# A change to a kernel

A Trainium2 kernel in raw Bass. Each change is traced through the code before it is run; then its result is given, and at the end why.

## The inputs

From the reference program:

~~~python
D_MODEL = 1024
BATCH = 1
SEQ = 256
DEPTH = 1
HEAD_DIM = 128
HEADS_PER_GROUP = 4
DILATED_GROUPS = ((128, 1), (512, 4), (2048, 16))
N_GROUPS = 3
N_ATTN_HEADS = N_GROUPS * HEADS_PER_GROUP
ATTN_QKV_WIDTH = N_ATTN_HEADS * HEAD_DIM
ATTN_OUT_WIDTH = HEADS_PER_GROUP * HEAD_DIM
BAND_BLOCK = 128
LRU_WIDTH = D_MODEL
LRU_HEADS = 4
LRU_HEAD_DIM = LRU_WIDTH // LRU_HEADS
CONV_WIDTH = 4
LRU_C = 8.0
D_FF = 2816
REL_BUCKETS = 32
REL_MAX_DISTANCE = 2048
NORM_EPS = 1e-6
N_BRANCHES = 2
W_IN_COLS = 3 * ATTN_QKV_WIDTH + 2 * LRU_WIDTH + N_BRANCHES * D_MODEL
GRID_W = 64
CTX_LEN = 256
MIX_WIDTH = D_MODEL
RWKV_WIDTH = MIX_WIDTH // 2
HEAD_SIZE = 64
RWKV_HEADS = RWKV_WIDTH // HEAD_SIZE
FNET_WIDTH = MIX_WIDTH - RWKV_WIDTH
FNET_GROUPS = 8
FNET_GROUP_W = FNET_WIDTH // FNET_GROUPS
DECAY_LORA = 64
ICLR_LORA = 64
GATE_LORA = 128
N_DIR = 2
SHIFT_WIDTH = 3 * RWKV_WIDTH + N_DIR * (DECAY_LORA + ICLR_LORA + GATE_LORA)
IN_WIDTH = SHIFT_WIDTH + FNET_WIDTH
TOP_K = 4
def setup_inputs(seed=0):
    out = dict(first_inputs(seed))
    for name, value in second_inputs(seed + 1).items():
        if name != "x":
            out[name + "_2"] = value
    return out
def setup_inputs(seed=0):
    import zlib
    import numpy as np
    out = dict(_drawn_inputs(seed))
    spreads = {}
    factors = {'lru_b_x': 8.0,
     'lru_b_a': 8.0,
     'ffn2_norm_post': 3.153,
     'b_ada_2': 3.713,
     'w2_decay_2': 8.0,
     'a0_2': 3.046,
     'a2_iclr_2': 3.723,
     'r_k_2': 6.254,
     'k_k_2': 3.706,
     'k_a_2': 3.397,
     'gn_g_2': 8.0,
     'gn_b_2': 32.005,
     'b_fno_2': 26.88,
     'b_router_2': 26.603,
     'b1_2': 27.597,
     'b2_2': 8.0,
     'ln2_b_2': 2.806,
     'ln1_b_2': 2.717}
    for name, (base, spread) in spreads.items():
        noise = np.random.default_rng([zlib.crc32(name.encode()), seed]).standard_normal(out[name].shape)
        drawn = base * np.exp(spread * noise) if base else spread * noise
        out[name] = __import__('jax').numpy.asarray(drawn.astype(out[name].dtype))
    for name, factor in factors.items():
        out[name] = (out[name] * factor).astype(out[name].dtype)
    return out
~~~

## The kernel

This version passes the check below. Parts that the changes do not touch are left out, as marked.

~~~python
import math
from contextlib import ExitStack
import concourse.bass as bass
from concourse import mybir
import numpy as np
F32 = mybir.dt.float32
I32 = mybir.dt.int32
U32 = mybir.dt.uint32
ALU = mybir.AluOpType
ACT = mybir.ActivationFunctionType
AX = mybir.AxisListType.X
P = 128
D = 1024
KD = D // P
# ... lines 15 to 17 left out
FT = FF // P
HG = 4
NG = 3
NHD = NG * HG
DILATION = (1, 4, 16)
BAND = 128
EXT = 384
LH = 8
NEG = -1.0e30
CH = 64
HN = 64
RH = 8
RW = RH * HN
NE = 32
TOPK = 4
BS = 128
NBIG = 4
HALF = 64
MC = 16
CHUNK = 2048
RING = 8
SLOT = 3072
DECAY = math.exp(-0.5)
DEEP = 2.0 ** 0.25
LIMIT = 7.0
RMS_EPS, LN_EPS, GN_EPS = 1e-6, 1e-5, 64e-5
N_FFN1 = 0
N_WIN = N_FFN1 + FT
REC_BEFORE = 18
N_LRU = N_WIN + REC_BEFORE
N_ATT = N_WIN + 23 + 2
N_REC = N_ATT + 2
N_OUT = N_REC + 3
N_FFN2 = N_OUT + 3
N_ADA = N_FFN2 + 1
ADA = 16
N_IN2 = N_FFN2 + FT + ADA
N_MOE = N_IN2 + 8
def win_slot(i):
    return N_WIN + i + (2 if i >= REC_BEFORE else 0)
def ffn_slot(tag, j):
    return N_FFN1 + j if tag == "f1" else N_FFN2 + j + min(j, ADA)
IN2_TILES = (3, 3, 3, 3, 2, 2, 2, 2)
def expert_blocks():
    singles = [(2 + i,) for i in range(NBIG)]
    pairs = [(r, r + 1) for r in range(2 + NBIG, NE, 2)]
    res, pairs = [], [(0, 1)] + pairs
    for kind in "222122212212221222":
        res.append((singles if kind == "1" else pairs).pop(0))
    assert not singles and not pairs
    return res
BLOCKS = expert_blocks()
NBLK = len(BLOCKS)
CAPACITY = [HALF] * 2 + [BS] * NBIG + [HALF] * (NE - 2 - NBIG)
assert sorted(r for b in BLOCKS for r in b) == list(range(NE))
W1_AT, W2_AT, MTOT = [], [], 0
for _s in range(NBLK + 1):
    if _s < NBLK:
        W1_AT.append(MTOT)
        MTOT += KD * len(BLOCKS[_s])
    if _s:
        W2_AT.append(MTOT)
        MTOT += KD // 2 * len(BLOCKS[_s - 1])
def w1_chunk(s, k, a):
# ... lines 82 to 88 stand in the diff
                for a in range(len(BLOCKS[s])):
                    used[w1_chunk(s, k, a)] = len(used) + 1
        if s:
            for i in range(KD // 2 * len(BLOCKS[s - 1])):
# ... lines 93 to 104 stand in the diff
    r, c = i[:, None], i[None, :]
    same = (r // CH) == (c // CH)
    cols = {}
    cols["ident"] = np.eye(P)
    ic, jc = (i % CH)[:, None], np.arange(CH)[None, :]
    cols["ident64"] = ic == jc
    for d in (0, 1):
        before = (r < c) if d == 0 else (r > c)
        cols[f"cum_exc{d}"] = -DECAY / 2 * (same & before)
        cols[f"cum_inc{d}"] = -DECAY / 2 * (same & (before | (r == c)))
        cols[f"cum_rem{d}"] = -DECAY / 2 * (same & ~before & (r != c))
        total = [cols[f"cum_{n}{d}"].sum(0)[:, None] for n in ("exc", "inc", "rem")]
        cols[f"base{d}"] = np.concatenate([total[0], total[1], -total[1], total[2]], 1)
        before = (ic < jc) if d == 0 else (ic > jc)
        cols[f"pair{d}"] = np.concatenate([before, before | (ic == jc)], 1)
        after = (ic > jc) if d == 0 else (ic < jc)
        cols[f"first{d}"] = after & ((ic // 2) == (jc // 2))
    for b in (1, 2, 4, 8, 16, 32):
        cols[f"lev{b}"] = ((ic // (2 * b)) == (jc // (2 * b))) & ((ic // b) != (jc // b))
    cols["chunks"] = -DECAY / 2 * ((r // CH) == np.arange(2)[None, :])
    cols["base_all"] = np.full((P, 1), -DECAY / 2 * CH)
    k = np.arange(HN)
    ang = 2 * np.pi * np.outer(k, k) / HN
    z = np.zeros((HN, HN))
    blk = lambda m: np.block([[m, z], [z, m]])
    cols["dft_c"] = np.concatenate([blk(np.cos(ang)), blk(np.sin(ang))], 1) / np.sqrt(HN)
    t = np.arange(S)
    ang = 2 * np.pi * ((np.outer(t, t)) % S) / S
    for tt in range(TT):
        cols[f"dft_t{tt}"] = np.cos(ang[tt * P:(tt + 1) * P]) / np.sqrt(S)
        cols[f"dft_s{tt}"] = -np.sin(ang[tt * P:(tt + 1) * P]) / np.sqrt(S)
    cols["earlier"] = r < c
    cols["ones"] = np.ones((P, P))
    cols["slots"] = np.tile(1 + np.arange(3 * BS)[None], (P, 1))
    cols["count"] = np.tile(np.arange(NE)[None], (P, 1))
    e = np.arange(NE)
    key = (NE - 1 - e) + (e < 2) * 65536.0
    cols["key_row"] = np.tile(key[None], (P, 1))
    cols["key_col"] = np.tile(key, 4)[:, None]
    cols["expert"] = np.tile(e, 4)[:, None]
    cols["own"] = (np.arange(P) % NE)[:, None] == np.arange(2)[None]
    cols["room"] = np.tile(BS - np.array(CAPACITY)[None], (P, 1))
    names, at = {}, 0
    for n, a in cols.items():
        names[n] = (at, a.shape[1])
        at += a.shape[1]
    blob = np.concatenate([np.asarray(a, np.float64) for a in cols.values()], 1).astype(f)
    return names, blob
def bias_constants():
    buckets, far = 32, 2048
    dist = 255 - np.arange(EXT)
    half = buckets // 2
    nf = np.maximum(dist, 1).astype(np.float32)
    large = half + (np.log(nf / half) / math.log(far / half) * (buckets - half)).astype(np.int32)
    bucket = np.where(dist < half, dist, np.minimum(large, buckets - 1))
    hot = np.zeros((buckets, NG, EXT), np.float32)
    mask = np.full((1, NG, EXT), NEG, np.float32)
    for g, d in enumerate(DILATION):
        ok = (dist >= 0) & (dist % d == 0) & (dist <= BAND * d)
        hot[bucket[ok], g, np.nonzero(ok)[0]] = 1.0
        mask[0, g, ok] = 0.0
    return hot.reshape(buckets, NG * EXT), mask.reshape(1, NG * EXT)
CONST_AT, CONST_BLOB = shape_constants()
NCONST = CONST_BLOB.shape[1]
# ... lines 169 to 181 left out
SHARED = {
    "pe_1": (("cols_tp", 2), ("ext_mm", 12), ("qk", 16), ("v", 4), ("att_scores", 8), ("lru", 14), ("rec2", 9),
             ("attb", 6), ("recb", 5), ("ctx_tp", 4), ("gate_tp", 1), ("hT2_tp", 4), ("in2", 12), ("xcs_mm", 8), ("spec_mm", 4), ("fno_mm", 4),
             ("rw_tp1", 1), ("out2_1", 2), ("rw_tp0", 1), ("out2_0", 2), ("h2_tp1", 2), ("fold_mm", 1), ("logits1", 1), ("h2_tp0", 2), ("logits0", 1),
# ... lines 186 to 189 left out
    "dve_1": (("cols", 3), ("ext", 12), ("qk_out1", 12), ("v_out1", 4), ("att_scored", 8), ("decay8", 1),
              ("lru_gx", 8), ("lru_ratio", 8), ("recT", 1), ("att_merged", 8), ("rec_merged", 8),
              ("modT", 2), ("fold", 4), ("gate_rows", 1), ("hT2", 4), ("cmu", 3), ("x0", 2), ("lat_shift", 16), ("xhat", 2), ("h2T0d", 4), ("top", 1), ("mask", 1), ("ranked", 1),
              ("sel0", 1), ("perm", 1), ("xs0", 4), ("cnt", 1), ("GT", 1), ("rkT", 1), ("sorted", 1), ("b2g", 1), ("acc0", 2)),
# ... lines 194 to 209 left out
def build(nc, x, out):
    with ExitStack() as ctx:
        table = {}
        counted = {}
        def sems(name):
            name = EVENT.get(name, (name, 0))[0]
            if name not in table:
                table[name] = ctx.enter_context(nc.semaphore(name))
            return table[name]
# ... lines 219 to 225 left out
        def at(name, n):
            return sems(name), n + EVENT.get(name, (name, 0))[1]
# ... lines 228 to 246 left out
        def area(base, sizes, start=0, limit=None):
            res, pos = [], start
            for shape in sizes:
# ... lines 250 to 253 left out
                elif len(shape) == 4:
# ... lines 255 to 300 left out
        (acc, rk, gw, mask, lg, top, idxf, ek, idx, cnt, ids, perm, rks, gws, GT, rkT, keys, ccol, rank) = area(
# ... lines 302 to 304 left out
        idx, cnt, ids = idx.bitcast(U32), cnt.bitcast(I32), ids.bitcast(I32)
# ... lines 306 to 332 left out
        for i, name in enumerate(("lru_w_x", "lru_w_a")):
# ... lines 334 to 345 left out
        for i, n in enumerate(IN2_TILES):
            wide(N_IN2 + i, x["w_in_2"][0], c0 * P, n * P, KD)
            c0 += n
        landed_at, per_slot = {}, [0] * RING
        for n in range(N_MOE):
            per_slot[n % RING] += 16 * len(loads[n])
            landed_at[n] = per_slot[n % RING]
        def landed(e, n):
            e.wait_ge(*at(f"w_landed{n % RING}", landed_at[n]))
        def send(e, n):
# ... lines 356 to 360 left out
            for dst, src in loads[n]:
                e.dma_start(dst, src).then_inc(sems(f"w_landed{n % RING}"), 16)
# ... lines 363 to 367 left out
        def half(nh):
            return slice(nh * 512, (nh + 1) * 512)
# ... lines 370 to 499 left out
        def ffn_down_pe(pe, tag, n, j, tiles=(0, 1)):
# ... lines 501 to 508 left out
            elif j == FT - 1:
# ... lines 510 to 546 left out
        def tiles_of(n0, widths):
            res, i, short = [], 0, 0
            for s, w in enumerate(widths):
# ... lines 550 to 578 left out
        def bias_pe(pe, i):
            if 0 <= i < NHD:
# ... lines 581 to 583 left out
                elif i == 0:
# ... lines 585 to 602 left out
        def setup_pool(p):
# ... lines 604 to 607 left out
            src = bass.AP(shear, P - 1, [[EXT - 1, P], [P * EXT, NHD], [1, S]])
# ... lines 609 to 750 left out
        def rec_pe(pe):
            for i in range(EARLY, NREC):
                if i - 4 >= LH:
                    pe.wait_ge(*at("gate_out", i - 4 - LH + 1))
                elif i - 4 >= EARLY:
# ... lines 756 to 758 left out
            for gi in range(2):
# ... lines 760 to 762 left out
                for o in range(LH):
# ... lines 764 to 766 left out
                    elif i >= 4:
# ... lines 768 to 780 left out
            for n, tiles in ((N_ATT, 6), (N_ATT + 1, 2)):
                def freed(i):
                    if i < 2:
                        pe.wait_ge(*at("gate_out2", i + 7))
                    elif i < 4:
# ... lines 786 to 1059 left out
        def gate_rows_pe(pe):
            pe.wait_ge(*at("modT", 2))
            for i, t in enumerate((16, 40)):
# ... lines 1063 to 1115 left out
        def in2_pe(pe):
# ... lines 1117 to 1125 left out
            for s, tiles in enumerate(IN2_TILES):
# ... lines 1127 to 1172 left out
        def in2_dve(d):
            for i, (m, s_) in enumerate(((-1.0, 1.0), (0.25, 0.0), (0.5, 0.0))):
# ... lines 1175 to 1240 left out
        VISITS = []
# ... lines 1242 to 1248 left out
        CHUNKS = [slice(c * CH, (c + 1) * CH) for c in range(2)]
# ... lines 1250 to 1260 left out
        def head(q, b):
            h_ = 2 * q + b
            return slice(h_ * HN, (h_ + 1) * HN)
# ... lines 1264 to 1268 left out
        def evacuated(e, sec, g):
            groups = GROUPS[sec][:g + 1]
            if groups[-1][1] == 1:
                e.wait_ge(*at("tok_k", TOK_K[sec] + sum(what == 1 for _, what in groups)))
            else:
                e.wait_ge(*at("tok_a", TOK_A[sec] + sum(what != 1 for _, what in groups)))
        def section_pe(pe, sec):
# ... lines 1276 to 1278 left out
            for g, (i, what) in enumerate(GROUPS[sec]):
# ... lines 1280 to 1282 left out
                if what == "g":
                    _, dr, tl = VISITS[4 + i]
# ... lines 1285 to 1292 left out
        def section_act(a, sec):
            nb = SPREAD[sec]
            for g, (i, what) in enumerate(GROUPS[sec]):
# ... lines 1296 to 1299 left out
        def section_dve(d, sec):
            nb = SPREAD[sec]
            for g, (i, what) in enumerate(GROUPS[sec]):
# ... lines 1303 to 1331 left out
        def decay_pe(pe, v):
            sec, dr, tl = VISITS[v]
            c0 = sec * S + tl * P
            dl = slice(dr * HN, (dr + 1) * HN)
# ... lines 1336 to 1338 left out
            elif v:
# ... lines 1340 to 1367 left out
        def with_rows(pe, v, columns):
            ar, wd = AR[v % 2], 2 if lat(v) else 1
            for q in range(HP):
                for b in range(2):
                    for c in range(2):
                        hb = slice(b * HN, (b + 1) * HN)
# ... lines 1374 to 1376 left out
        def products_pe(pe, v):
# ... lines 1378 to 1381 left out
            for q in range(HP):
                for b in range(2):
                    for c in range(2):
                        hb = slice(b * HN, (b + 1) * HN)
# ... lines 1386 to 1391 left out
        def known_pe(pe, v):
            sec, _, tl = VISITS[v]
# ... lines 1394 to 1414 left out
        def level_t_pe(pe, v, l):
            n = NL * v + l
            for g in range(2):
# ... lines 1418 to 1421 left out
                elif l == 0:
# ... lines 1423 to 1442 left out
        def gains_pe(pe, v):
            sec, _, tl = VISITS[v]
# ... lines 1445 to 1449 left out
            for q, b in PAIRS:
                for c, rows_ in enumerate(CHUNKS):
                    pe.matmul(ps[CHUNKS[b], 2 + c, q * HN:(q + 1) * HN], WU[rows_, HP * b + q, 0:HN], bk[rows_, 0, head(q, b)], start=True, stop=True)
            for q, b in PAIRS:
                o = slice((HP + q) * HN, (HP + q + 1) * HN)
                for c, rows_ in enumerate(CHUNKS):
                    pe.matmul(ps[CHUNKS[b], 2 + c, o], bk[rows_, 0, head(q, b)], WU[rows_, HP * b + q, HN:2 * HN],
                              start=(q == 0), stop=False, skip_group_check=True)
                for c, rows_ in enumerate(CHUNKS):
# ... lines 1459 to 1461 left out
        def queries_pe(pe, v):
            for q, b in PAIRS:
                for c, rows_ in enumerate(CHUNKS):
# ... lines 1465 to 1467 left out
        def within_pe(pe, v):
            sec, _, tl = VISITS[v]
            V, mb, mk = tokv(sec, tl, 2), MbT[v % 2], MkT[v % 2]
            pe.wait_ge(*at("Q_mm", v - 3))
            for q, b in PAIRS:
                s_, o = HP * b + q, slice((HP + q) * HN, (HP + q + 1) * HN)
# ... lines 1474 to 1478 left out
        def step_pe(pe, v, i):
# ... lines 1480 to 1487 left out
            o = [slice((HP + q) * HN, (HP + q + 1) * HN) for q in range(HP)]
            if lat(v):
                for q, b in PAIRS:
                    hb = slice(b * HN, (b + 1) * HN)
# ... lines 1492 to 1495 left out
            for q, b in PAIRS if (v, i) != (NV - 1, 1) else ():
                hb = slice(b * HN, (b + 1) * HN)
# ... lines 1498 to 1752 left out
        def level_dve(d, v, l):
            for g in range(2):
                d.wait_ge(*at("T_mm", 2 * (NL * v + l) + g + 1))
                hq = slice(HP * g, HP * (g + 1))
# ... lines 1757 to 1766 left out
        def local_dve(d, v):
            dr = VISITS[v][1]
            d.wait_ge(*at("FG_mm", v + 1))
            for c in (0, 1) if dr == 0 else (1, 0):
                hq = slice(HP * c, HP * (c + 1))
# ... lines 1772 to 1817 left out
        def output_last_dve(d, v):
# ... lines 1819 to 1827 left out
            tt(rw[:, tl, :], rw[:, tl, :], y0, ALU.add).then_inc(*up("v_end"))
            d.wait_ge(*now("v_end"))
# ... lines 1830 to 1838 left out
        def output_dve(d, v):
# ... lines 1840 to 1846 left out
            if v < 6:
                tt(rw[:, tl, :], y0, gt[v - 4], ALU.mult).then_inc(*up("v_end"))
            else:
                tt(y0, y0, gt[v - 4], ALU.mult).then_inc(*up("dve_own"))
                d.wait_ge(*now("dve_own"))
                tt(rw[:, tl, :], rw[:, tl, :], y0, ALU.add).then_inc(*up("v_end"))
            d.wait_ge(*now("v_end"))
        def rwkv_dve(d):
# ... lines 1855 to 1868 left out
            for v in range(NV + 1):
# ... lines 1870 to 1882 left out
                elif before and v - 2 >= 4:
# ... lines 1884 to 1947 left out
        def mid_pe(pe):
# ... lines 1949 to 1951 left out
            for tt in (1, 0):
                pe.wait_ge(*at("v_end", 3 if tt else 4))
# ... lines 1954 to 1966 left out
            for tt in (1, 0):
                pe.wait_ge(*at("xhat", 2 - tt))
# ... lines 1969 to 1981 left out
            bias_up_pe(pe, [k_("own", r, 1) for r in BLOCKS[0]])
# ... lines 1983 to 1995 left out
            mm(ps[0:1, 4, 0:NE], k_("expert", 0, 1, NE), perm[0:NE, :], start=True, stop=True)
# ... lines 1997 to 2003 left out
        def sorted_pe(pe):
            mm = pe.matmul
            pe.wait_ge(*at("cnt", 1))
# ... lines 2007 to 2015 left out
        def fold_pairs_pe(pe):
            for j in range(2):
                to = ps[:, 6, 0:16].rearrange("p (i c j) -> p i c j", c=4, j=2)[:, :, :, j]
                for part in range(2):
                    rows_ = slice(part * HALF, (part + 1) * HALF)
# ... lines 2021 to 2058 left out
        def normed_dve(d, tt):
# ... lines 2060 to 2063 left out
            d.tensor_scalar(h[:, tt, :], h[:, tt, :], stat[:, 24 + 2 * tt:25 + 2 * tt], r, ALU.subtract, ALU.mult).then_inc(*up("xhat"))
        def mid_dve(d):
# ... lines 2066 to 2098 left out
            d.wait_ge(*at("ek", TT))
            d.tensor_reduce(es, ek, AX, ALU.add).then_inc(*up("dve_own"))
            d.wait_ge(*now("dve_own"))
            d.reciprocal(es, es).then_inc(*up("dve_own"))
            d.wait_ge(*now("dve_own"))
            tt_(ek, ek, es.unsqueeze(2).to_broadcast([P, TT, TOPK]), ALU.mult).then_inc(*up("dve_own"))
            d.wait_ge(*now("dve_own"))
            tt_(eq, eq, ek.unsqueeze(3).to_broadcast(every), ALU.mult).then_inc(*up("dve_own"))
            d.wait_ge(*now("dve_own"))
            d.tensor_reduce(gw, eq.rearrange("p t k e -> p t e k"), AX, ALU.add).then_inc(*up("gw"))
            d.wait_ge(*now("gw"))
            d.wait_ge(*now("sel0"))
            select(d, 0, rk, gw, 1).then_inc(sems("sel"), 1)
            d.wait_ge(*at("totals_mm", 1))
            stt(keys, ps[:, 5, 0:NE], float(NE), k_("key_row"), ALU.mult, ALU.add).then_inc(*up("dve_own"))
            d.tensor_copy(ccol, ps[:, 5, NE:NE + 1]).then_inc(*up("dve_own"))
            d.wait_ge(*now("dve_own"))
            stt(rank, ccol, float(NE), k_("key_col"), ALU.mult, ALU.add).then_inc(*up("dve_own"))
            d.wait_ge(*now("dve_own"))
            ts(keys, keys, rank, None, ALU.is_gt).then_inc(*up("dve_own"))
            d.wait_ge(*now("dve_own"))
            d.tensor_reduce(rank, keys, AX, ALU.add).then_inc(*up("dve_own"))
            d.wait_ge(*now("dve_own"))
            ts(perm, count, rank, None, ALU.is_equal).then_inc(*up("perm"))
            d.wait_ge(*at("gathered", 1))
            d.wait_ge(*at("fold_pairs", 1))
            for k in range(4, 8):
                folded_dve(d, xsT[:, k, :], banks(6, 2)[:, k * BS:(k + 1) * BS], k, fold_pairs).then_inc(*up("xs0"))
            d.wait_ge(*at("ids_mm", 1))
            tt_(keys[0:1, :], ps[0:1, 4, NE:2 * NE], k_("room", 0, NE, 1), ALU.add).then_inc(*up("dve_own"))
            d.wait_ge(*now("dve_own"))
            d.tensor_reduce(stat[0:1, 61:62], keys[0:1, :], AX, ALU.max).then_inc(*up("dve_own"))
            d.wait_ge(*now("dve_own"))
            d.tensor_copy(ids[0:1, :], ps[0:1, 4, 0:NE])
            d.tensor_copy(cnt[0:1, NE:NE + 1], stat[0:1, 61:62])
            d.tensor_copy(cnt[0:1, 0:NE], keys[0:1, :]).then_inc(*up("cnt"))
            d.wait_ge(*at("turned", 1))
            d.tensor_copy(GT, ps[0:NE, 5, 0:S]).then_inc(*up("GT"))
            d.tensor_copy(rkT, ps[0:NE, 5, S:2 * S]).then_inc(*up("rkT"))
            d.wait_ge(*at("sorted_mm", 1))
            d.tensor_copy(rks[:, :, :], ps[:, 4, 0:2 * NE].rearrange("p (a b) -> p a b", b=NE)).then_inc(*up("dve_own"))
            d.tensor_copy(gws[:, :, :], ps[:, 4, 2 * NE:4 * NE].rearrange("p (a b) -> p a b", b=NE)).then_inc(*up("sorted"))
            d.wait_ge(*now("dve_own"))
            d.wait_ge(*now("sorted"))
            d.wait_ge(*at("gate_in1", 16))
            tt_(b2s, b2s, rowb[0:NE, 1, :], ALU.mult).then_inc(*up("b2g"))
        HOME = ([ringf[:, i * CHUNK:(i + 1) * CHUNK] for i in range(RING * SLOT // CHUNK)]
                + [arena[:, lo:lo + CHUNK] for lo in (2048, 4096, 8192, 10240)])
        PLACE = (10, 11, 8, 9, 6, 7, 12, 13, 0, 1, 2, 3, 4, 5, 14, 15)
        def wide_chunk(n):
            i = PLACE[n % MC]
            assert n % 2 == 0 and PLACE[n % MC + 1] == i + 1
            if i < RING * SLOT // CHUNK:
                return ringf[:, i * CHUNK:(i + 2) * CHUNK]
            lo = 2048 if i == 12 else 8192
            return arena[:, lo:lo + 2 * CHUNK]
        def chunk(n, pieces=1):
            return wide_chunk(n) if pieces == 2 else HOME[PLACE[n % MC]]
        def landing(n):
            r = n % MC
            return sems(f"w_landed{r}" if r < RING else f"m_landed{r}"), 16
        def landed_times(n):
            r = n % MC
            return LANDINGS[n] * 16 + (per_slot[r] if r < RING else 0)
# ... lines 2163 to 2211 stand in the diff
        def more_landed(pe, n, turn):
            last = max(m for m in range(MTOT) if m % MC == n and m in LANDINGS)
            pe.wait_ge(landing(n)[0], turn * 16 + (landed_times(last) + 16))
        def gather_pe(pe):
            for k in range(KD):
                for tt in range(TT):
                    ins = pe.matmul(banks(6, 2)[:, k * BS:(k + 1) * BS], h[:, tt, k // 2 * 2 * P + k % 2:(k // 2 + 1) * 2 * P:2], sel[:, tt, :], start=(tt == 0), stop=(tt == 1))
            ins.then_inc(sems("gathered"), 1)
        def select_tp_pe(pe):
            for tt in range(TT):
                ins = pe.transpose(ps[:, 4, tt * P:(tt + 1) * P], selg[:, tt, :], ident)
            ins.then_inc(sems("sel_tp"), 1)
        def bias_up_pe(pe, columns):
            w = P // len(columns)
            for q in range(4):
                rows_ = slice(q * NE, (q + 1) * NE)
                for a, c in enumerate(columns):
                    pe.matmul(ps[a * w:(a + 1) * w, q, :], c[rows_, :].to_broadcast([NE, w]), b1q[rows_, :], start=True, stop=False)
        def up_pe(pe, w, k, chunks):
            for q in range(4):
                for a in range(w):
                    n = P // w
                    ins = pe.matmul(ps[a * n:(a + 1) * n, q, :], xsT[:, k, a * n:(a + 1) * n], chunk(chunks[a])[:, q * 512:(q + 1) * 512],
                                    start=False, stop=(k == KD - 1))
                    if q == 3:
                        yield ins
        def down_pe(pe, w, c, at_):
            for j in range(2):
                for nh in range(2):
                    for a in range(w):
                        n = P // w
                        lo = j * D + nh * 512
                        ins = pe.matmul(ps[a * n:(a + 1) * n, 4 + nh, :], actT[:, 2 * c + j, a * n:(a + 1) * n], chunk(at_ + a)[:, lo:lo + 512],
                                        start=(c == 0 and j == 0), stop=(c == KD // 2 - 1 and j == 1))
                        if j == 1 and nh == 1:
                            yield ins
        def act_tp_pe(pe):
            for j in range(KD):
                ins = pe.transpose(banks(6, 2)[:, j * P:(j + 1) * P], act_[:, j // 2 * 2 * P + j % 2:(j // 2 + 1) * 2 * P:2], ident)
            ins.then_inc(sems("act_tp"), 1)
        def scatter_pe(pe, tt, src, biases, written):
            tokens = slice(tt * P, (tt + 1) * P)
            for nh in range(2):
                cut = slice(nh * 512, (nh + 1) * 512)
                written(nh)
                ins = pe.matmul(ps[:, 4 + 2 * tt + nh, :], src[:, tokens], ys[:, cut], start=True, stop=not biases)
                if biases:
                    ins = pe.matmul(ps[:, 4 + 2 * tt + nh, :], GT[:, tokens], b2s[:, cut], start=False, stop=True)
                ins.then_inc(sems("scat"), 1)
        def most_tokens(e):
            e.wait_ge(*at("cnt", 1))
            return e.value_load(cnt[0:1, NE:NE + 1], min_val=0, max_val=2 * S)
        def moe_more(e, turns, most, body):
            with e.If(most > BS):
                with e.Fori(0, NE) as i:
                    c = e.value_load(cnt[0:1, bass.ds(i, 1)], min_val=0, max_val=2 * S)
                    with e.Fori(1, 3) as b:
                        with e.If(c > b * BS):
                            n = e.snap(turns)
                            body(i, b, n)
                            e.reg_add(turns, turns, 1)
        def moe_pe(pe, turns):
            def fetch(s):
                pe.wait_ge(*at("sel", s + 1))
                if s >= 3:
                    pe.wait_ge(*at("acc", 2 * (s - 3) + 2))
                if s == 2:
                    pe.wait_ge(*at("actT", 1))
                select_tp_pe(pe)
                if s:
                    gather_pe(pe)
            def first(s):
                w = len(BLOCKS[s])
                if s:
                    pe.wait_ge(*at("xs", s + 1))
                    pe.wait_ge(*at("lin", s))
                    bias_up_pe(pe, [perm[:, r:r + 1] for r in BLOCKS[s]])
                for k in range(KD):
                    if s == 0 and k == 0:
                        pe.wait_ge(*at("xs", 1))
                    elif s == 0 and k == 4:
                        pe.wait_ge(*at("xs0", 4))
                        sorted_pe(pe)
                    chunks = [w1_chunk(s, k, a) for a in range(w)]
                    for n in chunks:
                        if k % 2 == 0:
                            moe_landed(pe, n)
                    for ins in up_pe(pe, w, k, chunks):
                        ins.then_inc(*up("m_used"))
            def second(s):
                w = len(BLOCKS[s])
                pe.wait_ge(*at("actT", s + 1))
                if s + 2 < NBLK:
                    pe.wait_ge(*at("selT", s + 3))
                elif s:
# ... lines 2307 to 2313 stand in the diff
                if s < NBLK:
                    first(s)
                if s == 0:
                    pe.wait_ge(*at("sorted", 1))
                    fetch(0)
                    pe.wait_ge(*at("selT", 1))
                if s + 1 < NBLK:
                    fetch(s + 1)
                if s:
                    second(s - 1)
                if s < NBLK:
                    pe.wait_ge(*at("act", s + 1))
                    if s + 1 < NBLK:
                        pe.wait_ge(*at("xs", s + 2))
                    elif s > 1:
                        pe.wait_ge(*at("acc", 2 * (s - 2) + 2))
                    act_tp_pe(pe)
                if s:
                    if s == 1:
                        pe.wait_ge(*at("b2g", 1))
                    scatter_pe(pe, 0, selT[:, (s - 1) % 3, :], s == 1, lambda nh: pe.wait_ge(*at("ys", 2 * (s - 1) + nh + 1)))
                    if s < NBLK:
                        pe.wait_ge(*at("actT", s + 1))
                    else:
                        pe.wait_ge(*at("acc", 2 * (s - 2) + 2))
                    scatter_pe(pe, 1, selT[:, (s - 1) % 3, :], s == 1, lambda nh: None)
            most = most_tokens(pe)
            pe.wait_ge(*at("acc", 2 * NBLK))
            def more(i, b, n):
                pe.wait_ge(*at("sel", n + (NBLK + 1)))
                select_tp_pe(pe)
                gather_pe(pe)
                pe.wait_ge(*at("xs", n + (NBLK + 1)))
                pe.wait_ge(*at("selT", n + (NBLK + 1)))
                bias_up_pe(pe, [pcol])
                for k in range(KD):
                    if k % 2 == 0:
                        more_landed(pe, k, n)
                    for ins in up_pe(pe, 1, k, [k]):
                        if k == KD - 1:
                            ins.then_inc(sems("more_up"), 1)
                pe.wait_ge(*at("act", n + (NBLK + 1)))
# ... lines 2356 to 2362 stand in the diff
                pe.wait_ge(*at("ys", n * 2 + (2 * NBLK + 2)))
                for tt in range(TT):
                    scatter_pe(pe, tt, selT[:, 0, :], False, lambda nh: None)
                pe.wait_ge(*at("acc", n * 2 + (2 * NBLK + 2)))
            moe_more(pe, turns, most, more)
        def moe_act(a, turns):
            act = a.activation
            xs_bank = banks(6, 2).rearrange("p (k n) -> p k n", k=KD)
            def fetch(to):
                act(selT[:, to, :], ps[:, 4, 0:S], ACT.Copy).then_inc(sems("selT"), 1)
            def gathered_in(ks):
                for k in ks:
                    ins = folded_act(a, xsT[:, k, :], xs_bank[:, k, :], k, fold_pairs)
                ins.then_inc(sems("xs"), 1)
            a.wait_ge(*at("gathered", 1))
            a.wait_ge(*at("fold_pairs", 1))
            gathered_in(range(4))
            a.wait_ge(*at("sel_tp", 1))
            fetch(0)
            for s in range(NBLK + 1):
                if s + 1 < NBLK:
                    a.wait_ge(*at("sel_tp", s + 2))
                    fetch((s + 1) % 3)
                if s < NBLK:
                    a.wait_ge(*at("glu", s + 1))
                    act(sig, glu, ACT.Sigmoid, scale=1.702).then_inc(sems("sig"), 1)
                if s + 1 < NBLK:
                    a.wait_ge(*at("gathered", s + 2))
                    gathered_in(range(KD))
                if s < NBLK:
                    a.wait_ge(*at("act_tp", s + 1))
                    act(actT[:, :, :], xs_bank, ACT.Copy).then_inc(sems("actT"), 1)
            most = most_tokens(a)
            def more(i, b, n):
                a.wait_ge(*at("sel_tp", n + (NBLK + 1)))
                fetch(0)
                a.wait_ge(*at("gathered", n + (NBLK + 1)))
                gathered_in(range(KD))
                a.wait_ge(*at("glu", n + (NBLK + 1)))
                act(sig, glu, ACT.Sigmoid, scale=1.702).then_inc(sems("sig"), 1)
                a.wait_ge(*at("act_tp", n + (NBLK + 1)))
                act(actT[:, :, :], xs_bank, ACT.Copy).then_inc(sems("actT"), 1)
            moe_more(a, turns, most, more)
        def select(d, s, ranks, gates_, part):
            w = len(BLOCKS[s])
            n = P // w
            lo, hi = BLOCKS[s][0], BLOCKS[s][-1] + 1
            shape = [P, TT, w, n]
            to = (sel, selg)[part].rearrange("p t (a n) -> p t a n", a=w)
            if part == 0:
                return d.tensor_tensor(to, k_("slots", 0, n).unsqueeze(1).unsqueeze(1).to_broadcast(shape),
                                       ranks[:, :, lo:hi].unsqueeze(3).to_broadcast(shape), ALU.is_equal)
            return d.tensor_tensor(to, sel.rearrange("p t (a n) -> p t a n", a=w), gates_[:, :, lo:hi].unsqueeze(3).to_broadcast(shape), ALU.mult)
        def select_both(d, s):
            select(d, s, rks, gws, 0).then_inc(*up("dve_own"))
            d.wait_ge(*now("dve_own"))
            select(d, s, rks, gws, 1).then_inc(sems("sel"), 1)
        def moe_dve(d, turns):
            ts, stt, tt_ = d.tensor_scalar, d.scalar_tensor_tensor, d.tensor_tensor
            hidden_in = banks(0, 4)
            def hidden(n):
                ts(glu, hidden_in[:, 0:2 * D:2], LIMIT, None, ALU.min).then_inc(sems("glu"), 1)
                ts(lin, hidden_in[:, 1:2 * D:2], LIMIT, -LIMIT, ALU.min, ALU.max).then_inc(sems("lin"), 1)
                d.wait_ge(*at("lin", n))
                d.wait_ge(*at("glu", n))
# ... lines 2428 to 2431 left out
            def gated():
                for nh in range(2):
                    cut = slice(nh * 512, (nh + 1) * 512)
# ... lines 2435 to 2449 left out
            for s in range(NBLK + 1):
                if s < NBLK:
                    d.wait_ge(*at("m_used", W1_AT[s] + KD * len(BLOCKS[s])))
                    hidden(s + 1)
                if s:
                    if s == NBLK:
                        most = most_tokens(d)
                        tt_(rks[:, :, :], rks[:, :, :], k_("room").unsqueeze(1).to_broadcast([P, TT, NE]), ALU.add).then_inc(sems("shifted"), 1)
                        d.wait_ge(*at("shifted", 1))
                    d.wait_ge(*at("m_used", W2_AT[s - 1] + KD // 2 * len(BLOCKS[s - 1])))
                    gated()
                    for tt in range(TT):
                        if s > 1:
                            d.wait_ge(*at("acc", 2 * (s - 2) + tt + 1))
                        if s == NBLK:
                            for nh in range(2):
                                d.wait_ge(*at("scat", 4 * (s - 1) + 2 * tt + nh + 1))
                                cut = slice(nh * 512, (nh + 1) * 512)
# ... lines 2468 to 2482 left out
            def more(i, b, n):
                d.tensor_copy(rke, rks[:, :, bass.ds(i, 1)].rearrange("p a b -> p (a b)"))
                d.tensor_copy(pcol, perm[:, bass.ds(i, 1)])
                d.tensor_copy(gwe, gws[:, :, bass.ds(i, 1)].rearrange("p a b -> p (a b)")).then_inc(sems("cols_e"), 1)
                d.wait_ge(*at("cols_e", n + 1))
                at_ = const[:, bass.ds(b * BS + CONST_AT["slots"][0], BS)]
# ... lines 2489 to 2494 left out
                d.wait_ge(*at("m_used", n + (MTOT + 1)))
# ... lines 2496 to 2548 left out
        def load_rows(e, which, name_in):
            for name, n in which:
# ... lines 2551 to 2554 left out
                elif len(src.shape) == 2:
# ... lines 2556 to 2558 left out
        def _(e):
# ... lines 2560 to 2566 left out
            moe_sync(e, turns)
            for tt in range(TT):
                e.wait_ge(*at("ln_x", 1 + tt))
                e.dma_start(out[0, tt * P:(tt + 1) * P, :], acc[:, tt, :]).then_inc(sems("out_done"), 16)
            e.wait_ge(*at("out_done", 16 * TT))
        @block.scalar
        def _(a):
            a.dma_start(ident, x["const"][:, 0:P]).then_inc(sems("const_in"), 16)
            load_rows(a, COLUMN_ROWS[0:1], "row0_in")
            load_rows(a, COLUMN_ROWS[1:ROWS_ACT], "rows_in_a")
            a.wait_ge(*at("x_in1", 16))
            a.dma_start(const[:, P:NCONST], x["const"][:, P:NCONST]).then_inc(sems("const_rest"), 16)
            a.wait_ge(*at("const_in", 16))
            first_norm_act(a)
            ffn_act(a, "f1", lambda j: None)
            between_act(a, "p1", "mix", 0.5, "mix_norm_pre")
            a.wait_ge(*at("cols", 3))
            softplus_act(a)
            qkv_out(a, lambda o, i: a.activation(o, i, ACT.Copy), 0)
            attn_act(a)
            rec_act(a)
            between_act(a, "pm", "f2", 1.0, "ffn2_norm_pre")
            in2_act(a)
            ffn_act(a, "f2", beside_act(a))
            into_in2_act(a)
            in2_shift_act(a)
            rwkv_act(a)
            mid_act(a)
            turns = a.alloc_register("further_blocks_a")
            a.reg_mov(turns, 0)
            moe_act(a, turns)
            a.wait_ge(*at("ln_var", 3))
            a.activation(stat[:, 36:38], stat[:, 36:38], ACT.Sqrt).then_inc(*up("ln_root"))
        @block.vector
        def _(d):
            first_norm_dve(d)
            ffn_dve(d, "f1", lambda j: setup_end_dve(d) if j == 2 else bias_dve(d, j - 4))
            between_dve(d, "p1", "mix", "mix_norm_pre")
            qkv_out(d, d.tensor_copy, 1)
            attn_dve(d)
            rec_dve(d)
            between_dve(d, "pm", "f2", "ffn2_norm_pre")
            ffn_dve(d, "f2", beside_dve(d))
            into_in2_dve(d)
            in2_dve(d)
            d.wait_ge(*at("in2_const", IN2_CONST))
            rwkv_dve(d)
            mid_dve(d)
            turns = d.alloc_register("further_blocks_d")
            d.reg_mov(turns, 0)
            moe_dve(d, turns)
        @block.gpsimd
        def _(p):
            load_rows(p, COLUMN_ROWS[ROWS_ACT:], "rows_in_p")
            p.dma_start(hot[:, :], x["hot"]).then_inc(sems("hot_in"), 16)
            p.dma_start(maskb[:, :], x["mask"][0].partition_broadcast(P)).then_inc(sems("hot_in"), 16)
            p.dma_start(table_sb[:, :], x["rel_bias_table"]).then_inc(sems("hot_in"), 16)
            for i, (name, tag) in enumerate((("ffn1_norm_post", "p0"), ("mix_norm_post", "p1"), ("ffn2_norm_post", "pm"))):
                if i:
                    p.wait_ge(*at("post_free", nth(POSTS, tag, 4, 4)))
                p.dma_start(post[:, :], x[name][0].partition_broadcast(P)).then_inc(sems("post_in"), 16)
                if i == 0:
                    setup_pool(p)
            load2_pool(p)
# ... lines 2631 to 2636 stand in the diff
            pre_pe(pe, "f1")
            ffn_pe(pe, "f1", lambda j: setup_end_pe(pe) if j == 1 else bias_pe(pe, j - 4))
            pe.wait_ge(*at("const_rest", 16))
            qkv_pe(pe)
            attn_pe(pe)
            rec_pe(pe)
            pre_pe(pe, "f2")
            ffn_pe(pe, "f2", beside_pe(pe))
            in2_pe(pe)
            rwkv_pe(pe)
            mid_pe(pe)
            turns = pe.alloc_register("further_blocks_pe")
            pe.reg_mov(turns, 0)
            moe_pe(pe, turns)
INPUTS = ("x", "ffn1_norm_pre", "ffn1_norm_post", "ffn1_w_gate", "ffn1_w_up", "ffn1_w_down", "mix_norm_pre",
          "mix_norm_post", "w_in", "rel_bias_table", "conv_w", "conv_b", "lru_w_x", "lru_b_x", "lru_w_a", "lru_b_a",
          "lru_a_param", "w_attn_branch", "w_rec_branch", "w_out", "ffn2_norm_pre", "ffn2_norm_post", "ffn2_w_gate",
          "ffn2_w_up", "ffn2_w_down", "c_2", "ctx_2", "c_ctx_2", "ln0_g_2", "ln0_b_2", "w_ada_2", "b_ada_2", "w_in_2",
          "mu_shift_2", "w0_2", "w2_decay_2", "a0_2", "a2_iclr_2", "g2_gate_2", "r_k_2", "k_k_2", "k_a_2", "gn_g_2",
          "gn_b_2", "w_fno_2", "b_fno_2", "w_out_2", "ln1_g_2", "ln1_b_2", "w_router_2", "b_router_2", "w1_2", "b1_2",
          "w2_2", "b2_2", "ln2_g_2", "ln2_b_2")
def kernel(**inputs):
    import concourse.bacc as bacc
    from concourse.bass_utils import run_bass_kernel_spmd
    nc = bacc.Bacc("TRN2", target_bir_lowering=False, num_devices=1)
    arrays = {name: np.ascontiguousarray(inputs[name]) for name in INPUTS}
    arrays.update(const=CONST_BLOB, hot=BIAS_HOT, mask=BIAS_MASK)
    given = {name: nc.dram_tensor("in_" + name, a.shape, mybir.dt.from_np(a.dtype), kind="ExternalInput").ap()
             for name, a in arrays.items()}
    out = nc.dram_tensor("out", (1, S, D), F32, kind="ExternalOutput").ap()
    build(nc, given, out)
    res = run_bass_kernel_spmd(nc, [{"in_" + name: a for name, a in arrays.items()}], core_ids=[0])
    return res.results[0]["out"]
~~~

## The check

Each version is built for the chip and then run in the instruction-level simulator with its race detector on. The run must end, and the outputs must be finite and agree with the reference within bounds. A version can fail by a data race, a semaphore race, a deadlock, NaN or inf, wrong values, a read of memory that it has not written, or a refusal by the build. The simulator fills memory that was never written with NaN and refuses most reads of bytes that still belong to an earlier tile.

## Change 1, to the kernel above

~~~diff
--- before.py
+++ after.py
@@ -82,7 +82,7 @@
     w = len(BLOCKS[s])
     return W1_AT[s] + 2 * (k // 2 * w + a) + k % 2
 def chunk_tables():
-    used, landings, landed_in = {}, {}, [0] * MC
+    used, landings, second, landed_in = {}, {}, {}, [0] * MC
     for s in range(NBLK + 1):
         if s < NBLK:
             for k in range(KD):
@@ -93,12 +93,14 @@
                 used[W2_AT[s - 1] + i] = len(used) + 1
     for s in range(NBLK + 1):
         pieces = [W1_AT[s] + i for i in range(0, KD * len(BLOCKS[s]), 2)] if s < NBLK else []
-        pieces += [W2_AT[s - 1] + i for i in range(KD // 2 * len(BLOCKS[s - 1]))] if s else []
         for n in pieces:
             landed_in[n % MC] += 1
             landings[n] = landed_in[n % MC]
-    return used, landings
-USED_AT, LANDINGS = chunk_tables()
+        if s:
+            for i in range(KD // 2 * len(BLOCKS[s - 1])):
+                second[W2_AT[s - 1] + i] = len(second)
+    return used, landings, second
+USED_AT, LANDINGS, SECOND = chunk_tables()
 def shape_constants():
     f = np.float32
     i = np.arange(P)
@@ -2163,49 +2165,55 @@
         def w1_load(e, n, expert, c):
             e.dma_start(chunk(n, 2).rearrange("p (j n) -> p j n", j=2),
                         x["w1_2"][0, expert, 2 * c * P:2 * (c + 1) * P, :].rearrange("a (p j) n -> p (a j) n", j=2)).then_inc(*landing(n))
-        def w2_load(e, n, expert, c):
+        def w2_load(e, n, expert, c, landed_sem):
             e.dma_start(chunk(n).rearrange("p (j n) -> p j n", j=2),
-                        x["w2_2"][0, expert, 2 * c * P:2 * (c + 1) * P, :].rearrange("a (p j) n -> p (a j) n", j=2)).then_inc(*landing(n))
+                        x["w2_2"][0, expert, 2 * c * P:2 * (c + 1) * P, :].rearrange("a (p j) n -> p (a j) n", j=2)).then_inc(landed_sem, 16)
+        def second_landing(n):
+            return sems(f"w2_landed{SECOND[n] % 8}"), 16 * (SECOND[n] // 8 + 1)
+        def room(e, n):
+            if n < 2:
+                pass
+            elif n < 8:
+                e.wait_ge(*at("v_end", 4))
+            elif n < 14:
+                e.wait_ge(*at("out2_0", 2))
+            elif n < MC:
+                e.wait_ge(*at("xhat", 2))
+            else:
+                e.wait_ge(*at("m_used", USED_AT[n - MC]))
+        def moe_pool(e):
+            for s in range(NBLK):
+                blk = BLOCKS[s]
+                if s == 1:
+                    e.wait_ge(*at("cnt", 1))
+                expert = {}
+                for r in blk:
+                    expert[r] = bass.ds(e.value_load(ids[0:1, r:r + 1], min_val=0, max_val=NE - 1), 1) if s else slice(r, r + 1)
+                for c in range(KD // 2):
+                    for a, r in enumerate(blk):
+                        n = W2_AT[s] + c * len(blk) + a
+                        room(e, n)
+                        w2_load(e, n, expert[r], c, second_landing(n)[0])
         def moe_sync(e, turns):
-            expert = {0: slice(0, 1), 1: slice(1, 2)}
-            def room(n):
-                if n < 2:
-                    pass
-                elif n < 8:
-                    e.wait_ge(*at("v_end", 4))
-                elif n < 14:
-                    e.wait_ge(*at("out2_0", 2))
-                elif n < MC:
-                    e.wait_ge(*at("xhat", 2))
-                else:
-                    e.wait_ge(*at("m_used", USED_AT[n - MC]))
-            for s in range(NBLK + 1):
-                if s < NBLK:
-                    blk = BLOCKS[s]
-                    if s == 1:
-                        e.wait_ge(*at("cnt", 1))
-                    if s:
-                        for r in blk:
-                            expert[r] = bass.ds(e.value_load(ids[0:1, r:r + 1], min_val=0, max_val=NE - 1), 1)
-                    for c in range(KD // 2):
-                        for a, r in enumerate(blk):
-                            n = W1_AT[s] + 2 * (c * len(blk) + a)
-                            room(n + 1)
-                            w1_load(e, n, expert[r], c)
-                if s:
-                    blk = BLOCKS[s - 1]
-                    for c in range(KD // 2):
-                        for a, r in enumerate(blk):
-                            n = W2_AT[s - 1] + c * len(blk) + a
-                            room(n)
-                            w2_load(e, n, expert[r], c)
+            for s in range(NBLK):
+                blk = BLOCKS[s]
+                if s == 1:
+                    e.wait_ge(*at("cnt", 1))
+                expert = {}
+                for r in blk:
+                    expert[r] = bass.ds(e.value_load(ids[0:1, r:r + 1], min_val=0, max_val=NE - 1), 1) if s else slice(r, r + 1)
+                for c in range(KD // 2):
+                    for a, r in enumerate(blk):
+                        n = W1_AT[s] + 2 * (c * len(blk) + a)
+                        room(e, n + 1)
+                        w1_load(e, n, expert[r], c)
             def more(i, b, n):
                 e.wait_ge(*at("m_used", n + MTOT))
                 one = bass.ds(e.value_load(ids[0:1, bass.ds(i, 1)], min_val=0, max_val=NE - 1), 1)
                 for c in range(KD // 2):
                     w1_load(e, 2 * c, one, c)
                 for c in range(KD // 2):
-                    w2_load(e, KD + c, one, c)
+                    w2_load(e, KD + c, one, c, sems(f"w_landed{2 * c + 1}"))
             moe_more(e, turns, most_tokens(e), more)
         def moe_landed(pe, n):
             pe.wait_ge(landing(n)[0], landed_times(n))
@@ -2307,7 +2315,7 @@
                     pe.wait_ge(*at("acc", 2 * (s - 1) + 1))
                 for c in range(KD // 2):
                     for a in range(w):
-                        moe_landed(pe, W2_AT[s] + c * w + a)
+                        pe.wait_ge(*second_landing(W2_AT[s] + c * w + a))
                     for ins in down_pe(pe, w, c, W2_AT[s] + c * w):
                         ins.then_inc(*up("m_used"))
             for s in range(NBLK + 1):
@@ -2356,7 +2364,7 @@
                 act_tp_pe(pe)
                 pe.wait_ge(*at("actT", n + (NBLK + 1)))
                 for c in range(KD // 2):
-                    more_landed(pe, KD + c, n)
+                    pe.wait_ge(sems(f"w_landed{2 * c + 1}"), n * 16 + (per_slot[2 * c + 1] + 16))
                     for ins in down_pe(pe, 1, c, KD + c):
                         if c == KD // 2 - 1:
                             ins.then_inc(sems("m_used"), 1)
@@ -2631,6 +2639,7 @@
             in2_pool(p)
             rwkv_pool(p)
             load_last(p)
+            moe_pool(p)
         @block.tensor
         def _(pe):
             setup_pe(pe)
~~~

### Trace

**Step 1, hunks.**
- `chunk_tables`: `LANDINGS` now counts only first-matrix pieces. A new map `SECOND` numbers the second-matrix chunks 0, 1, 2, …
- Loaders: `w2_load` takes its semaphore as an argument. `second_landing` gives `w2_landed{SECOND % 8}` and the value 16·(SECOND//8+1). `room` moves out. `moe_pool` issues the w2 loads of the blocks from gpsimd, and `moe_sync` keeps the w1 loads and the loads of `more`.
- `more`: w2 loads into chunks 8..11 now signal `w_landed1,3,5,7`.
- `second(s)` on PE waits on `second_landing`. PE's `more` waits on `w_landed{2c+1}`.
- gpsimd gains `moe_pool(p)` after `load_last(p)`.

**Step 2, chunk numbers.** The string is "222122212212221222", with 1 at positions 3, 7, 10 and 14, so NBLK = 18. W1 of block 0 is 0..15, W1[1] is 16..31, W2[0] is 32..39, W1[2] is 40..55, W2[1] is 56..63, W1[3] is 64..71, W2[2] is 72..79, W1[4] is 80..95 and W2[3] is 96..99. The total is 14·24 + 4·12 = 384 = MTOT. At the end W1[17] is 352..367, W2[16] is 368..375 and W2[17] is 376..383. `second[...] = len(second)` evaluates the right side first, so numbering starts at 0. W2[16] gets 112..119 and W2[17] gets 120..127.

**Step 3, are chunk slots still protected when two queues write them?** Each w2 load runs `room(e, n)`; since n ≥ 32, it takes `m_used >= USED_AT[n - MC]`. A w1 piece from n = 16 on waits for n+1−16. The previous occupant of each slot has been read by the matmul that gave that count, and that matmul followed its landing wait. For W2[0], n=32 waits for chunk 16, which is ordinal 17. For W1[4], n=80 waits for chunk 65. The last, n=383, waits for chunk 367. Splitting the queues takes nothing from these waits. The memory side is closed.

Every load of the blocks from chunk 16 on waits on a use of a chunk with a smaller number, at least 15 back. PE consumes W1[s] and then W2[s-1]. A w2 load no longer blocks a w1 load, nor the reverse. No cycle appears in the printed waits.

**Step 5, are the expert ids written before gpsimd reads them?** `moe_pool` waits `at("cnt", 1)` at s == 1 before any `value_load`. On DVE the copy to `ids` precedes the copy that increments `cnt` in the same queue. The Trainium skill (PSUM page) calls the VectorE queue strict FIFO, and the sync engine relies on the same event for the same bytes. Block 0 uses `slice(r, r + 1)`. DRAM to SBUF is a legal plain DMA from gpsimd, with fp32 on both sides as before.

**Step 6, w1 landings.** Pieces are even, so they count on `w_landed0,2,4,6` and `m_landed8,10,12,14`. Reuse of a slot's semaphore follows `room(n + 1)`, after the older piece was used. `more_landed` picks `last` among members of `LANDINGS`, so its threshold is the last w1 landing plus 16·(turn+1). For k = 0, 2, 4, 6 such members exist. The counts agree.

**Step 7, the odd `w_landed` semaphores in `more`.** In the main MoE loop nothing now increments them, so their value is `per_slot[2c+1]`. Turn n adds 16, and the wait is n·16 + per_slot + 16. Sync waits `m_used >= n + MTOT` between turns. This agrees, and there is no leftover reader of `m_landed9`.

**Step 8, can two w2 loads on one `w2_landed` semaphore be in flight together?** Loads k and k+8 share one.
- First trips: k=0 is n=32, and k=8 is n=56. The latter waits for chunk 40, in W1[2], which PE uses after all of W2[0]. Load 0 has landed.
- A single next: k=16 is n=72, which waits for chunk 56. That is exactly k=8, so it has landed and been used.
- Across a single: k=24 is n=96, which waits for chunk 80 in W1[4], used after W2[2] (k=16..23). k=32 is n=120, which waits for 104 in W1[5], used after W2[3] (k=24..27). Both are ordered.
- The other singles at 7, 10 and 14 have double neighbours, and the same two shapes repeat.

**Step 9, the last trip.** No W1[18] lies between W2[16] and W2[17]. Load 112 is n=368 and load 120 is n=376, both on `w2_landed0`. Load 120 waits for chunk 376−16 = 360. That is offset 8 of W1[17], so k=4, a=0, with ordinal 352 + 8 + 1 = 361. PE's first use of W2[16] has ordinal 369, and its landing wait sits in `second(16)`, after `first(17)`. So `m_used >= 361` says nothing about load 112 having landed. Load 112 itself is issued only at chunk 352's use, ordinal 353, which is eight matmul groups earlier.

The PE wait for n=368 is `w2_landed0 >= 16*15 = 240`, and load 112 lifts the semaphore from 224 to 240. If load 120 is in flight too, its increments can fill that count. The same holds for all eight pairs (368+i, 376+i).

**Step 10, does the queue order them?** Both come from gpsimd. The Trainium skill's DMA page says two DMAs through the same engine are not ordered in completion, and warns that two in flight on one semaphore can pass a wait of 16·(k+1) before DMA k has fully landed. Seven loads lie between them, each with only a `room` wait on W1[17], and no landing wait. Nothing printed orders load 120's increments with the 240 wait. The old code used a semaphore per slot, so reuse there demanded the use of chunk n−16 in that same slot.

**Step 11, semaphore count.** Eight new names are added, and four odd `m_landed` names disappear. The total cannot be formed, because the name tables are partly left out. Some risk of a build refusal remains.

**Step 12, weighing.** Slots, ids, w1 counts and the `more` path hold. The fault is the last block: eight modulo-8 semaphores carry two outstanding loads each, with an intermediate wait that either can help meet. A detector that orders increments through waits should report this as a semaphore race on `w2_landed*` at `second(16)`. Bytes would usually land in time, so values are the weaker forecast. A pass is possible only if the simulator treats one gpsimd queue's completions as ordered.

Verdict before the run: it fails with a semaphore race (chance of passing: 17 in 100).

### Result

The version failed with a semaphore race.

~~~text
SemaphoreRace: PE (I-15761) waits for semaphore $245 w2_landed0 >= 240, which can be met by Pool (I-6673) (incremented it to 240) and also by Pool (I-6739) (incremented it to 256): on hardware the wait may pass after either.
~~~

## Trying a fix

Step 9 found this fault: `w2_landed0 >= 240` is the PE wait for chunk 368, and Pool's 256 comes from chunk 376. A repair must hold each last-block load until chunk `n - 8` is used; waiting adds no semaphore name, unlike sixteen semaphores, and mends all eight pairs.

~~~diff
--- before.py
+++ after.py
@@ -2194,4 +2194,6 @@
                         n = W2_AT[s] + c * len(blk) + a
                         room(e, n)
+                        if s == NBLK - 1:
+                            e.wait_ge(*at("m_used", USED_AT[n - 8]))
                         w2_load(e, n, expert[r], c, second_landing(n)[0])
         def moe_sync(e, turns):
~~~

Chunk 376 now waits for `m_used >= 369`, which PE gives only after its 240 wait on chunk 368, so the increment to 256 is ordered behind that wait; the other seven pairs follow alike. `second(16)` needs no load of W2[17], so no cycle arises. Earlier blocks were already ordered by `room`. The remaining risk is a second fault hidden behind the first message, such as one in the changed `more` path. Chance of passing: 88 in 100.

The patched version passed the check.

The pass bears out that delaying the last block's loads ends the reported race; the patched version was not run on a chip. It cures the fault and keeps both queues and all eight semaphores. It gives up issuing W2[17] loads before PE has used their partners in W2[16]. Waiting for the use of chunk `n - 8` was one repair and not, as the try puts it, a must: a wait on gpsimd for the full count of the earlier load on the same semaphore would also do, because the later increments would then follow those that PE's wait counts. A modulus of 16 in `second_landing` would also separate these loads, though the semaphore total is left out. No run shows that the changed `more` path was exercised.

## Why change 1 failed

An increment that a wait did not count is safe if ordered after that wait, or after the increments it counted; the last block's increments had neither order. The message says that the wait may pass after either increment, and the Trainium skill's DMA page warns of the same for two DMAs in flight on one semaphore. Before the change, each slot had its own semaphore, and `room` followed the slot's last use, so its landing had been waited for. A chip could multiply by partly stale weights (not run).

The trace in hindsight. Step 9 decided it, and its arithmetic holds when recounted: MTOT is 384, and chunk 360 is k=4, a=0 of `W1[17]`. Step 8's cases hold too, and the patched version passed with the earlier blocks' waits unchanged.

Step 10 took from the DMA page that one Pool queue gives no completion order, and the message agrees. The result settles step 11's doubt, which rested on left-out name tables: the build accepted the eight new semaphores. It also settles step 12's reserve that completions of one gpsimd queue might count as ordered. The message shows one pair; the other seven follow from the code alone.

To carry over. When DMA loads move from a semaphore per buffer slot to a rotating set, and each load has a wait of its own, check for each reuse, the last block included, that the load is issued after the consumer's wait on the previous load of that semaphore, or after that previous load's full count has arrived. A wait that protects the buffer need not protect the semaphore.
